# A change to a kernel

A Trainium2 kernel in raw Bass. Each change is traced through the code before it is run; then its result is given, and at the end why.

## The inputs

From the reference program:

~~~python
D_MODEL = 1024
BATCH = 1
SEQ = 256
DEPTH = 2
PLE_DIM = 256
NORM_EPS = 1e-6
N_EVEN = (DEPTH + 1) // 2
N_ODD = DEPTH // 2
CHUNK = 64
MIX_WIDTH = D_MODEL
GLA_HEADS = 4
GLA_DV = MIX_WIDTH // (2 * GLA_HEADS)
GLA_DK = GLA_DV // 2
GLA_GATE_RANK = 16
GLA_GATE_NORM = 16.0
RET_HEADS = 4
RET_DV = MIX_WIDTH // (2 * RET_HEADS)
RET_DK = RET_DV // 2
ROPE_BASE = 10000.0
EVEN_SPLIT_SIZES = (GLA_HEADS * GLA_DK, GLA_HEADS * GLA_DK, GLA_HEADS * GLA_DV, GLA_HEADS * GLA_DV, GLA_GATE_RANK, RET_HEADS * RET_DK, RET_HEADS * RET_DK, RET_HEADS * RET_DV, RET_HEADS * RET_DV)
EVEN_PROJ = sum(EVEN_SPLIT_SIZES)
POOL_WINDOWS = (2, 4, 8, 16)
POOL_GROUPS = 4
POOL_WIDTH = MIX_WIDTH // 2
POOL_GROUP_WIDTH = POOL_WIDTH // POOL_GROUPS
S5_H = 16
S5_P = 64
S5_WIDTH = MIX_WIDTH - POOL_WIDTH
S5_GROUPS = S5_WIDTH // S5_H
DT_MIN = 1e-3
DT_MAX = 1e-1
PEER_HEADS = 8
PEER_NKEYS = 128
PEER_EXPERTS = PEER_NKEYS * PEER_NKEYS
PEER_TOPK = 16
PEER_DKEY = 256
PEER_BLOCK = 128
~~~

The reference program's inputs, by name, type and shape:

~~~text
x: float32 [1, 256, 1024]
p: float32 [2, 1, 256, 256]
positions: int32 [256]
norm_mix_w: float32 [2, 1024]
norm_ffn_w: float32 [2, 1024]
norm_ple_w: float32 [2, 1024]
final_norm_w: float32 [1024]
ev_w_in: float32 [1, 1024, 3088]
ev_gla_w_up: float32 [1, 16, 256]
ev_gla_b_up: float32 [1, 256]
ev_gla_norm_w: float32 [1, 128]
ev_ret_norm_w: float32 [1, 512]
ev_w_out: float32 [1, 1024, 1024]
od_w_in: float32 [1, 1024, 1024]
od_pool_w: float32 [1, 4, 128, 128]
od_pool_scale: float32 [1, 512]
od_s5_a_re: float32 [1, 32, 64]
od_s5_a_im: float32 [1, 32, 64]
od_s5_log_dt: float32 [1, 32]
od_s5_b_re: float32 [1, 32, 64, 16]
od_s5_b_im: float32 [1, 32, 64, 16]
od_s5_c_re: float32 [1, 32, 16, 64]
od_s5_c_im: float32 [1, 32, 16, 64]
od_s5_d: float32 [1, 32, 16]
od_s5_w_glu: float32 [1, 512, 512]
od_s5_b_glu: float32 [1, 512]
od_w_out: float32 [1, 1024, 1024]
peer_w_q: float32 [2, 1024, 2048]
peer_sub_keys: float32 [2, 8, 2, 128, 128]
peer_u: float32 [2, 16384, 1024]
peer_v: float32 [2, 16384, 1024]
ple_w_proj: float32 [2, 256, 1024]
ple_w_gate: float32 [2, 1024, 1024]
~~~

## The kernel

This version passes the check below. Parts that the changes do not touch are left out, as marked.

~~~python
from contextlib import ExitStack
import numpy as np
import concourse.bass as bass
from concourse import mybir
ALU = mybir.AluOpType
ACT = mybir.ActivationFunctionType
F32 = mybir.dt.float32
F32R = mybir.dt.float32r
I32 = mybir.dt.int32
U32 = mybir.dt.uint32
AX_X = mybir.AxisListType.X
P = 128
SEQ = 256
NB = SEQ // P
D = 1024
DC = D // P
DEPTH = 2
EPS = 1e-6
CHUNK = 64
HEADS = 8
HD = 64
PAIRS = HEADS // 2
GATE_RANK = 16
GATE_NORM = 16.0
NKEYS = 128
TOPK = 16
PH = 8
HP = 2 * PH
PLE = 256
S5_TILES = 16
AHEAD = 36
NG = SEQ // 4
WINDOWS = (2, 4, 8, 16)
TWO_PI = 2.0 * np.pi
ROUND = 1.5 * 2.0 ** 23
# ... lines 36 to 38 left out
PI_LOW = 3.1415925
LOWEST = -3.4e38
OUTPUTS = []
def plan_outputs():
    def add(taker, *names):
        OUTPUTS.extend((n, taker) for n in names)
    def transposed(site):
        add("dve", *[f"xnT{site}.{i}" for i in range(4)])
    def peer(layer):
        add("act", *[f"q{layer}.{i}" for i in range(8)])
        add("act", *[f"scores{layer}.{i}" for i in range(8)])
        add("act", *[f"routes{layer}.{i}" for i in range(2)])
    def ple(layer):
        add("act", *[f"gate{layer}.{i}" for i in range(4)])
        add("dve", *[f"ple{layer}.{i}" for i in range(4)])
# ... lines 54 to 71 left out
    for half in range(2):
# ... lines 73 to 81 left out
NUMBER = {name: n for n, (name, _) in enumerate(OUTPUTS)}
RANK = {name: sum(t == taker for _, t in OUTPUTS[:n]) for n, (name, taker) in enumerate(OUTPUTS)}
CONST = {}
def constants():
# ... lines 86 to 89 left out
    scale = HD ** -0.5
# ... lines 91 to 99 left out
    parts = [
        ("ident", np.eye(P)), ("iota", np.tile(p, (P, 1))), ("iota16", np.tile(p[:16], (P, 1))),
        ("gend", gend), ("kdec", kdec), ("freq", np.tile(freq, (P, 1))),
        ("retmask", retmask.reshape(P, -1)), ("qdec", qdec.reshape(P, -1)), ("starts", np.tile(starts, (P, 1))),
        ("time", np.tile(t, (P, 1))),
# ... lines 105 to 109 left out
    count = np.stack([1.0 / np.minimum(t + 1.0, w) for w in WINDOWS])
    return (np.concatenate([a for _, a in parts], axis=1).astype(np.float32),
            np.tile(count.reshape(1, -1), (P, 1)).astype(np.float32))
NCONST = constants()[0].shape[1]
COL = {}
# ... lines 115 to 118 left out
NCOL = sum(w for _, w in COL.values())
SITES = ("mix0", "ffn0", "ple0", "mix1", "ffn1", "ple1")
def program(nc, consts, counts, cols, rows, pos, x, pT, w_even, w_ra, w_up, w_out0, w_odd, w_pool, s5_b, s5_c,
            w_glu, w_out1, w_q, keys, u_tab, v_tab, w_ple, w_gate, out):
    with ExitStack() as ctx:
        def sb(name, shape, dt=F32):
            return ctx.enter_context(nc.sbuf_tensor(name, shape, dt))
        def sem(name):
            return ctx.enter_context(nc.semaphore(name))
        banks = [ctx.enter_context(nc.psum_tensor(f"bank{i}", [P, 512], F32)) for i in range(8)]
        big = sb("big", [P, 32768])
        raw = sb("raw", [P, 4096])
# ... lines 131 to 136 left out
        routesT = sb("routesT", [P, 3, SEQ])
        small = sb("small", [P, 600])
        def C(name):
            a, b = CONST[name]
            return cst[:, a:b]
        def K(name, i=0, n=None):
            a, w = COL[name]
            return col[:, a + i:a + (i + n if n else w)]
        def region(base, a, n):
            return base[:, a:a + n]
# ... lines 147 to 159 left out
        s_odd = sem("w_odd_loaded")
        s_s5 = sem("s5_loaded")
        s_late = sem("glu_pool_loaded")
        s_u = [sem(f"u_loaded{i}") for i in range(2)]
        s_v = [sem(f"v_loaded{i}") for i in range(2)]
        s_out = sem("out_stored")
        pe_out = sem("pe_output")
        taken = {"act": sem("act_took"), "dve": sem("dve_took")}
# ... lines 168 to 190 left out
        s_best = sem("best_minus_max")
        s_exp = sem("best_exp")
        s_route = sem("routes_ready")
        s_ab = sem("onehot_ready")
        s_wps = sem("w_psum_ready")
        s_wsb = sem("w_ready")
        s_wmul = sem("w_times_hidden")
        s_xh = sem("x_high_ready")
        s_xl = sem("x_low_ready")
        s_uh = sem("u_high_ready")
        s_ul = sem("u_low_ready")
        s_uused = sem("u_halves_used")
        s_vh = sem("v_high_ready")
        s_vl = sem("v_low_ready")
        s_vused = sem("v_halves_used")
# ... lines 206 to 220 left out
        count = {}
        def done(eng, ins, s):
            count[s] = count.get(s, 0) + 1
            ins.then_inc(s, 1)
            eng.wait_ge(s, count[s])
        def took(eng, ins, who):
            done(eng, ins, taken[who])
        def output(pe, name):
            n = NUMBER[name]
            if n >= 8:
                before, taker = OUTPUTS[n - 8]
                pe.wait_ge(taken[taker], RANK[before] + 1)
            return banks[n % 8]
        def arrive(eng, name):
            eng.wait_ge(pe_out, NUMBER[name] + 1)
            return banks[NUMBER[name] % 8]
        def ready(eng, name):
            eng.wait_ge(taken[dict(OUTPUTS)[name]], RANK[name] + 1)
        wring = [region(big, 4096 * i, 4096).rearrange("p (c n) -> p c n", c=DC) for i in range(3)]
        at = [12288]
        def place(n):
            a = at[0]
            at[0] += n
            assert at[0] <= 32768, at[0]
            return region(big, a, n)
# ... lines 246 to 248 left out
        QT = place(1024).rearrange("p (q t) -> p q t", q=PAIRS)
        KT = place(1024).rearrange("p (q t) -> p q t", q=PAIRS)
        QI = place(1024).rearrange("p (q t) -> p q t", q=PAIRS)
        KI = place(1024).rearrange("p (b f) -> p b f", b=NB)
        Vf = place(2048)
        V = Vf.rearrange("p (b f) -> p b f", b=NB)
        MT = Vf.rearrange("p (c t) -> p c t", c=DC)
        SGf = place(2048)
        SG = SGf.rearrange("p (b f) -> p b f", b=NB)
        qrf = place(2048)
        QKB = qrf[:, 0:1024].rearrange("p (b f) -> p b f", b=NB)
        ROT = qrf[:, 1024:2048].rearrange("p (b f) -> p b f", b=NB)
        SQ = qrf
        ST = place(1024).rearrange("p (b h i) -> p b h i", b=NB, h=HEADS)
        STATE = place(1536).rearrange("p (n q e) -> p n q e", n=3, q=PAIRS)
        Of = place(2048)
        O = Of.rearrange("p (b f) -> p b f", b=NB)
# ... lines 266 to 275 left out
        SGL = region(big, 2560, 1024).rearrange("p (c t) -> p c t", c=4)
        PM = region(big, 3584, 1024).rearrange("p (c t) -> p c t", c=4)
        P1 = region(big, 4608, 1024).rearrange("p (c t) -> p c t", c=4)
        P2 = region(big, 5632, 1024).rearrange("p (c t) -> p c t", c=4)
        INV = region(big, 6656, 1024).rearrange("p (c t) -> p c t", c=4)
        cosE = region(big, 8192, 2048).rearrange("p (j t) -> p j t", j=8)
        sinE = region(big, 10240, 2048).rearrange("p (j t) -> p j t", j=8)
        VS = region(big, 12288, 4096)
        YS = region(big, 16384, 4096)
        WS = region(big, 20480, 4096)
# ... lines 286 to 288 left out
        UC = region(big, 27648, 1024).rearrange("p (c t) -> p c t", c=4)
        UD = region(big, 28672, 1024).rearrange("p (c t) -> p c t", c=4)
        MT1 = region(big, 29696, 2048).rearrange("p (c t) -> p c t", c=DC)
        Z = region(big, 31744, 1024).rearrange("p (c t) -> p c t", c=4)
        YD = SGL
        wq = region(big, 0, 16384).rearrange("p (c n) -> p c n", c=DC)
        qT = region(big, 16384, 4096).rearrange("p (g t) -> p g t", g=HP)
        SC = region(big, 20480, 4096).rearrange("p (b g k) -> p b g k", b=NB, g=HP)
        keysT = region(big, 24576, 2048).rearrange("p (g k) -> p g k", g=HP)
        CAND = region(big, 26624, 2048).rearrange("p (h c) -> p h c", h=PH)
        EQ = region(big, 28672, 2048)
        tk = [region(big, 30720 + 256 * i, 256) for i in range(8)]
        W = big[:, :].rearrange("p (b t) -> p b t", t=SEQ)
        OH = xnT[:, :, :].rearrange("p c t -> p (c t)").rearrange("p (b w t k) -> p b w t k", b=2, w=2, t=4)
        PF = [xnT[:, i, :] for i in range(2)]
        xh = halves[:, 0:2048].rearrange("p (c t) -> p c t", c=DC)
        xl = halves[:, 2048:4096].rearrange("p (c t) -> p c t", c=DC)
        uh, ul, vh, vl = [[halves[:, 4096 + 1024 * k + 512 * i:4608 + 1024 * k + 512 * i] for i in range(2)]
                          for k in range(4)]
        ph, pl = [[halves[:, 8192 + 512 * k + 256 * i:8448 + 512 * k + 256 * i] for i in range(2)] for k in range(2)]
        halves_of = [(uh, ul), (vh, vl)]
        uraw = [raw[:, 1024 * i:1024 * i + 1024] for i in range(2)]
        vraw = [raw[:, 2048 + 1024 * i:3072 + 1024 * i] for i in range(2)]
        wgate = region(big, 0, 8192).rearrange("p (c n) -> p c n", c=DC)
        wple = region(big, 8192, 2048).rearrange("p (c n) -> p c n", c=2)
        pTs = region(big, 10240, 512).rearrange("p (c t) -> p c t", c=2)
        GT = region(big, 12288, 2048).rearrange("p (b f) -> p b f", b=NB)
        def sm(i, n):
            return small[:, i:i + n]
        def over_b(eng, body, start, stop):
            pairs = (stop - start) // 2
            with eng.Fori(0, pairs) as it:
                for k in range(2):
                    body(it * 2 + (start + k), it + (start + k) // 2, (start + k) % 2)
            if (stop - start) % 2:
                body(stop - 1, (stop - 1) // 2, (stop - 1) % 2)
        def after(eng, s, value):
            if not isinstance(value, int) or value > 0:
                eng.wait_ge(s, value)
        block = ctx.enter_context(nc.Block())
        @block.sync
        def _(sp):
            sp.dma_start(h[:, :, :], x).then_inc(s_x, 16)
            sp.dma_start(cst[:, :], consts).then_inc(s_const, 16)
            sp.dma_start(col[:, :], cols).then_inc(s_const, 16)
            sp.dma_start(posi[:, :], pos).then_inc(s_const, 16)
            sp.dma_start(wra, w_ra).then_inc(s_wra, 16)
            sp.dma_start(wup, w_up).then_inc(s_up, 16)
            for g in range(3):
                sp.dma_start(wring[g], w_even[g]).then_inc(s_win[g], 16)
            sp.dma_start(mix_row, rows[:, 0:D]).then_inc(s_row, 16)
            for g in range(3, 6):
                sp.wait_ge(pe_out, NUMBER[("kaT", "va.1", "ga.1")[g - 3]] + 1)
                sp.dma_start(wring[g % 3], w_even[g]).then_inc(s_win[g % 3], 16)
            for i in range(2):
                sp.wait_ge(pe_out, NUMBER[("qkb.1", "vb.1")[i]] + 1)
                sp.dma_start(wout0[i], w_out0[:, 4 * i:4 * i + 4, :]).then_inc(s_wout, 16)
            for layer in range(DEPTH):
                if layer:
                    sp.wait_ge(taken["dve"], RANK["ple0.3"] + 1)
                    sp.dma_start(wodd, w_odd).then_inc(s_odd, 16)
                    sp.dma_start(s5b, s5_b).then_inc(s_s5, 16)
                    sp.dma_start(s5c, s5_c).then_inc(s_s5, 16)
                    sp.dma_start(wout1[0], w_out1[:, 0:4, :]).then_inc(s_wout, 16)
                    sp.wait_ge(pe_out, NUMBER["udT.1"] + 1)
                    sp.dma_start(wglu, w_glu).then_inc(s_late, 16)
                    sp.dma_start(wpool, w_pool).then_inc(s_late, 16)
                    sp.dma_start(INV, counts).then_inc(s_late, 16)
                    sp.wait_ge(s_xst, 2)
                    sp.dma_start(wout1[1], w_out1[:, 4:8, :]).then_inc(s_wout, 16)
                sp.wait_ge(pe_out, NUMBER[f"mix{layer}.3"] + 1)
                for q in range(2):
                    sp.dma_start(wq[:, 4 * q:4 * q + 4, :], w_q[layer, :, 4 * q:4 * q + 4, :]).then_inc(s_wq, 16)
                sp.dma_start(keysT, keys[layer]).then_inc(s_keys, 16)
                for s in range(2):
                    sp.dma_start(uraw[s], u_tab[layer, s]).then_inc(s_u[s], 16)
                    sp.dma_start(vraw[s], v_tab[layer, s]).then_inc(s_v[s], 16)
                b0 = NKEYS * layer
                def load_u(b, s):
                    sp.wait_ge(s_ul, b * 2 + (2 * b0 - 2))
                    sp.dma_start(uraw[s], u_tab[layer, bass.ds(b, 1)].rearrange("o p n -> p (o n)")).then_inc(s_u[s], 16)
                def load_v(b, s):
                    sp.wait_ge(s_vl, b * 2 + (2 * b0 - 2))
                    sp.dma_start(vraw[s], v_tab[layer, bass.ds(b, 1)].rearrange("o p n -> p (o n)")).then_inc(s_v[s], 16)
                def load_both(b, h_, s):
                    load_u(b + 1, 1 - s)
                    load_v(b, s)
                over_b(sp, lambda b, h_, s: load_u(b, s), 2, AHEAD + 2)
                over_b(sp, lambda b, h_, s: load_v(b, s), 2, AHEAD + 1)
                over_b(sp, load_both, AHEAD + 1, NKEYS - 1)
                load_v(NKEYS - 1, 1)
                sp.wait_ge(s_p, NKEYS * (layer + 1))
                sp.dma_start(wgate, w_gate[layer]).then_inc(s_ple, 16)
                sp.dma_start(wple, w_ple[layer]).then_inc(s_ple, 16)
                sp.dma_start(pTs, pT[layer]).then_inc(s_ple, 16)
            sp.dma_start(final_row, rows[:, D:2 * D]).then_inc(s_row, 16)
            sp.wait_ge(s_fin, 2)
            sp.dma_start(out, xs).then_inc(s_out, 16)
            sp.wait_ge(s_out, 16)
        @block.tensor
        def _(pe):
            def emit(name, ins):
                ins.then_inc(pe_out, 1)
            def transpose_norm(site):
                for i in range(4):
                    B, c0 = i // 2, 4 * (i % 2)
                    pe.wait_ge(s_xs, 2 * site + B + 1)
                    o = output(pe, f"xnT{site}.{i}")
                    for c in range(4):
                        last = pe.transpose(o[:, c * P:(c + 1) * P], xs[:, B, (c0 + c) * P:(c0 + c + 1) * P], ident)
                    emit(f"xnT{site}.{i}", last)
                ready(pe, f"xnT{site}.3")
            def product(o, pairs):
                for i, (a, b) in enumerate(pairs):
                    last = pe.matmul(o, a, b, start=(i == 0), stop=(i == len(pairs) - 1))
                return last
            def tokens_by(name, lhs, rhs, n=DC):
                for i in range(4):
                    B, hf = i // 2, i % 2
                    o = output(pe, f"{name}.{i}")
                    emit(name, product(o[:, :], [(lhs[:, c, B * P:(B + 1) * P], rhs(c)[:, 512 * hf:512 * hf + 512])
                                                 for c in range(n)]))
# ... lines 411 to 478 left out
                def dst(p, hh):
                    return o[CHUNK * p:CHUNK * p + CHUNK, P * (hh % 4):P * (hh % 4) + P]
# ... lines 481 to 507 left out
            for layer in range(DEPTH):
# ... lines 509 to 577 left out
                def hidden(b, s, bank_free, hi=uh, lo=ul):
                    after(pe, bank_free, b + (b0 - 1))
                    for half in range(2):
                        pe.wait_ge(s_ul, b * 2 + (2 * b0 + half + 1))
                        for c in range(4):
                            u_hi, u_lo = [u[half][:, c * P:(c + 1) * P] for u in (hi, lo)]
                            x_hi, x_lo = xh[:, 4 * half + c, :], xl[:, 4 * half + c, :]
                            pe.matmul(banks[s][:, 0:SEQ], u_lo, x_hi, start=(half == 0 and c == 0), stop=False)
                            pe.matmul(banks[s][:, 0:SEQ], u_hi, x_lo, start=False, stop=False)
                            last = pe.matmul(banks[s][:, 0:SEQ], u_hi, x_hi, start=False, stop=(half == 1 and c == 3))
                        last.then_inc(s_uused, 1)
                def gated(b, s, first=False, final=False, hi=vh, lo=vl):
                    pe.wait_ge(s_p, b + (b0 + 1))
                    for hf in range(2):
                        pe.wait_ge(s_vl, b * 2 + (2 * b0 + hf + 1))
                        for B in range(NB):
                            acc = banks[4 + 2 * B + hf][:, :]
                            p_hi, p_lo = [x[s][:, B * P:(B + 1) * P] for x in (ph, pl)]
                            pe.matmul(acc, p_lo, hi[hf], start=first, stop=False, skip_group_check=True)
                            pe.matmul(acc, p_hi, lo[hf], start=False, stop=False, skip_group_check=True)
                            last = pe.matmul(acc, p_hi, hi[hf], start=False, stop=final, skip_group_check=True)
                        last.then_inc(s_vused, 1)
                ready(pe, f"scores{layer}.7")
                pe.wait_ge(s_xl, layer + 1)
                for b in range(2):
                    hidden(b, b, s_gelu, *halves_of[b])
                over_b(pe, lambda b, h_, s: hidden(b, s, s_gelu, *halves_of[s]), 2, AHEAD)
                pe.wait_ge(s_gelu, b0 + AHEAD)
                for B in range(NB):
                    pe.wait_ge(s_route, NB * layer + B + 1)
# ... lines 608 to 610 left out
                    emit("routes", last)
                ready(pe, f"routes{layer}.1")
                def gate_group(g, k, first):
                    pe.wait_ge(s_ab, g + (NG * layer + 1))
                    if not first:
                        pe.wait_ge(s_wmul, g + (NG * layer - 3))
                    for t in range(4):
                        last = pe.matmul(banks[k][:, P * t:P * t + P], OH[:, k % 2, 0, t, :], OH[:, k % 2, 1, t, :],
                                         start=True, stop=True)
                    last.then_inc(s_wps, 1)
                for g in range(4):
                    gate_group(g, g, True)
                with pe.Fori(1, NG // 4) as it:
                    for k in range(4):
                        gate_group(it * 4 + k, k, False)
                pe.wait_ge(s_wmul, NG * (layer + 1))
                gated(0, 0, True, False, *halves_of[0])
                over_b(pe, lambda b, h_, s: gated(b, s, False, False, *halves_of[s]), 1, AHEAD - 1)
                def both(b, h_, s):
                    hidden(b + 1, 1 - s, s_p)
                    gated(b, s)
# ... lines 632 to 639 left out
        def _(act):
            def step(ins):
                done(act, ins, a_step)
            def copy_out(name, dst, src=None, func=ACT.Copy, **kw):
                o = arrive(act, name)
                took(act, act.activation(dst, (o[:, :] if src is None else src(o)), func, **kw), "act")
            def norm_rstd(site):
                act.wait_ge(s_var, site + 1)
                done(act, act.activation(sm(4, 2), sm(2, 2), ACT.Sqrt), s_rstd)
# ... lines 649 to 692 left out
            for layer in range(DEPTH):
                if layer:
# ... lines 695 to 711 left out
                    for half in range(2):
                        act.wait_ge(s_ang, half + 1)
                        ang = YS[:, 0:2048]
                        act.activation(sinE.rearrange("p j t -> p (j t)"), ang, ACT.Sin).then_inc(s_sin, 1)
                        act.activation(cosE.rearrange("p j t -> p (j t)"), ang, ACT.Sin, scale=0.5).then_inc(s_sin, 1)
                    ready(act, "ys.1")
                    done(act, act.activation(Z.rearrange("p c t -> p (c t)"), YD.rearrange("p c t -> p (c t)"),
# ... lines 719 to 730 left out
                if layer:
                    act.wait_ge(s_uused, 2 * NKEYS * layer)
                done(act, act.activation(xh, xnT[:, :, :], ACT.Copy), s_xh)
                for m in range(8):
                    copy_out(f"q{layer}.{m}", qT[:, 2 * m:2 * m + 2, :].rearrange("p g t -> p (g t)"))
                for i in range(8):
                    B, g0 = i // 4, 4 * (i % 4)
                    copy_out(f"scores{layer}.{i}", SC[:, B, g0:g0 + 4, :].rearrange("p g k -> p (g k)"))
                b0 = NKEYS * layer
                def high(b, h_, s, raws, loaded, parts, signal, used, back=1):
                    act.wait_ge(loaded[s], h_ * 16 + (8 * b0 + 16))
                    for half in range(2):
                        after(act, used, b * 2 + (2 * b0 + half + 1 - 2 * back))
                        act.activation(parts[half], raws[s][:, 512 * half:512 * half + 512], ACT.Copy).then_inc(signal, 1)
                def high_u(b, h_, s):
                    high(b, h_, s, uraw, s_u, uh, s_uh, s_uused)
                def high_v(b, h_, s):
                    high(b, h_, s, vraw, s_v, vh, s_vh, s_vused)
                def high_u_ahead(b, h_, s):
                    high(b, h_, s, uraw, s_u, halves_of[s][0], s_uh, s_uused, 2)
                def high_v_ahead(b, h_, s):
                    high(b, h_, s, vraw, s_v, halves_of[s][0], s_vh, s_vused, 2)
                def gelu(b, s, dst):
                    act.wait_ge(s_uused, b * 2 + (2 * b0 + 2))
                    act.activation(dst, banks[s][:, 0:SEQ], ACT.Gelu).then_inc(s_gelu, 1)
                def ahead(b, h_, s):
                    high_u_ahead(b + 1, h_ + s, 1 - s)
                    gelu(b, s, big[:, bass.ds(b * SEQ, SEQ)])
                act.wait_ge(pe_out, NUMBER[f"q{layer}.7"] + 1)
                high_u_ahead(0, 0, 0)
                for b in range(2):
                    ahead(b, 0, b)
                over_b(act, ahead, 2, AHEAD - 1)
                gelu(AHEAD - 1, (AHEAD - 1) % 2, big[:, (AHEAD - 1) * SEQ:AHEAD * SEQ])
                act.wait_ge(s_best, NB * (layer + 1))
                done(act, act.activation(tk[4], tk[4], ACT.Exp), s_exp)
                for B in range(NB):
                    o = arrive(act, f"routes{layer}.{B}")
                    took(act, act.activation(routesT[:, :, B * P:(B + 1) * P],
                                             o[:, 0:384].rearrange("p (k t) -> p k t", k=3), ACT.Copy), "act")
                with act.Fori(0, NG // 4) as it:
                    for k in range(4):
                        act.wait_ge(s_wps, it * 4 + (NG * layer + k + 1))
                        act.activation(W[:, AHEAD:NKEYS, bass.ds(it * 16 + 4 * k, 4)],
                                       banks[k][:, :].rearrange("p (t b) -> p b t", t=4)[:, AHEAD:NKEYS, :],
                                       ACT.Copy).then_inc(s_wsb, 1)
                for b in range(2):
                    high_v_ahead(b, 0, b)
                over_b(act, high_v_ahead, 2, AHEAD - 1)
                act.wait_ge(s_vused, 2 * b0 + 2 * (AHEAD - 1))
                high_u(AHEAD, AHEAD // 2, 0)
                high_v_ahead(AHEAD - 1, AHEAD // 2 - 1, 1)
                def gelu_v(b, h_, s):
                    gelu(b, s, banks[s][:, 0:SEQ])
                    high_v(b, h_, s)
                def u_gelu_v(b, h_, s):
                    high_u(b + 1, h_ + s, 1 - s)
                    gelu_v(b, h_, s)
# ... lines 789 to 795 left out
        def _(pool):
            for B in range(NB):
                ready(pool, f"sT.{B}")
                for p in range(2):
                    v = ST[CHUNK * p:CHUNK * p + CHUNK, B, 0:4, :]
                    done(pool, pool.affine_select(out=v, in_=v, compare_op=ALU.is_ge, fill=0.0, base=0,
                                                  pattern=[[0, 4], [1, CHUNK]], channel_multiplier=-1), s_masked_p)
            for layer in range(DEPTH):
                def low_u(b, h_, s):
                    for half in range(2):
                        pool.wait_ge(s_uh, b * 2 + (2 * NKEYS * layer + half + 1))
                        hi, lo = halves_of[s]
                        pool.tensor_tensor(lo[half], uraw[s][:, 512 * half:512 * half + 512], hi[half].bitcast(F32),
                                           ALU.subtract).then_inc(s_ul, 1)
                over_b(pool, low_u, 0, AHEAD)
        @block.vector
        def _(dve):
            def step(ins):
                done(dve, ins, v_step)
            def bcast(ap, shape, axis):
                return ap.unsqueeze(axis).to_broadcast(shape)
            def norm_scale(site):
                for B in range(NB):
                    step(dve.tensor_tensor_reduce(xs[:, B, :], h[:, B, :], h[:, B, :], 1.0, 0.0, ALU.mult, ALU.add,
                                                  sm(B, 1)))
                step(dve.tensor_scalar(sm(0, 2), sm(0, 2), 1.0 / D, EPS, ALU.mult, ALU.add))
                done(dve, dve.reciprocal(sm(2, 2), sm(0, 2)), s_var)
                dve.wait_ge(s_rstd, site + 1)
            def norm(site):
                norm_scale(site)
                for B in range(NB):
                    done(dve, dve.tensor_scalar(xs[:, B, :], h[:, B, :], sm(4 + B, 1), None, ALU.mult), s_xs)
                for i in range(4):
                    B, c0 = i // 2, 4 * (i % 2)
                    o = arrive(dve, f"xnT{site}.{i}")
                    w = K(SITES[site], c0, 4)
                    took(dve, dve.tensor_tensor(xnT[:, c0:c0 + 4, B * P:(B + 1) * P],
                                                o[:, :].rearrange("p (c t) -> p c t", c=4),
                                                bcast(w, [P, 4, P], 2), ALU.mult), "dve")
            def add_to_h(name):
                for i in range(4):
                    o = arrive(dve, f"{name}.{i}")
                    hv = h[:, i // 2, 512 * (i % 2):512 * (i % 2) + 512]
                    took(dve, dve.tensor_tensor(hv, hv, o[:, :], ALU.add), "dve")
            def reduce_angle(ang, k):
                step(dve.tensor_scalar(k, ang, 1.0 / TWO_PI, ROUND, ALU.mult, ALU.add))
                step(dve.tensor_scalar(k, k, -ROUND, None, ALU.add))
                for c in (C1, C2, C3):
                    step(dve.scalar_tensor_tensor(out=ang, in0=k, scalar=-c, in1=ang, op0=ALU.mult, op1=ALU.add))
                return dve.tensor_scalar(ang, ang, PI_LOW, -PI_LOW, ALU.min, ALU.max)
# ... lines 846 to 953 left out
            for layer in range(DEPTH):
# ... lines 955 to 989 left out
                    def angles(half):
                        a3 = YS[:, 0:2048].rearrange("p (j t) -> p j t", j=8)
                        step(dve.tensor_tensor(a3, bcast(C("time"), [P, 8, SEQ], 1),
                                               bcast(sm(132 + 8 * half, 8), [P, 8, SEQ], 2), ALU.mult))
                        done(dve, reduce_angle(YS[:, 0:2048], YS[:, 2048:4096]), s_ang)
# ... lines 995 to 1107 left out
                def onehots(g, k, first):
                    if not first:
                        dve.wait_ge(s_wps, g + (NG * layer - 1))
                    for t in range(4):
                        dve.tensor_scalar(OH[:, k % 2, 0, t, :], iota, routesT[:, 0, bass.ds(g * 4 + t, 1)],
                                          routesT[:, 2, bass.ds(g * 4 + t, 1)], ALU.is_equal, ALU.mult)
                    dve.tensor_tensor(OH[:, k % 2, 1, :, :], bcast(iota, [P, 4, NKEYS], 1),
                                      bcast(routesT[:, 1, bass.ds(g * 4, 4)], [P, 4, NKEYS], 2),
                                      ALU.is_equal).then_inc(s_ab, 1)
                def times_hidden(g, k):
                    dve.wait_ge(s_wsb, g + (NG * layer + 1))
                    wv = W[:, 0:AHEAD, bass.ds(g * 4, 4)]
                    dve.tensor_tensor(wv, banks[k][:, :].rearrange("p (t b) -> p b t", t=4)[:, 0:AHEAD, :], wv,
                                      ALU.mult).then_inc(s_wmul, 1)
# ... lines 1122 to 1130 left out
                    times_hidden(g, g % 4)
                b0 = NKEYS * layer
                dve.wait_ge(s_wmul, NG * (layer + 1))
                def low(b, s, raws, hi, lo, from_act, signal):
                    for half in range(2):
                        dve.wait_ge(from_act, b * 2 + (2 * b0 + half + 1))
                        dve.tensor_tensor(lo[half], raws[s][:, 512 * half:512 * half + 512], hi[half].bitcast(F32),
                                          ALU.subtract).then_inc(signal, 1)
                def two_parts(b, s, src):
                    dve.tensor_copy(ph[s], src).then_inc(s_pf, 1)
                    dve.wait_ge(s_pf, b + (b0 + 1))
                    dve.tensor_tensor(pl[s], src, ph[s].bitcast(F32), ALU.subtract).then_inc(s_p, 1)
                def stored(b, h_, s):
                    after(dve, s_vused, b * 2 + (2 * b0 - 2))
                    two_parts(b, s, W[:, bass.ds(b, 1), :].rearrange("p o t -> p (o t)"))
                    low(b, s, vraw, *halves_of[s], s_vh, s_vl)
                def gate_and_v(b, h_, s):
                    dve.wait_ge(s_gelu, b + (b0 + 1))
                    dve.wait_ge(s_vused, b * 2 + (2 * b0 - 2))
                    dve.tensor_tensor(PF[s], banks[s][:, 0:SEQ], W[:, bass.ds(b, 1), :].rearrange("p o t -> p (o t)"),
                                      ALU.mult).then_inc(s_pm, 1)
                    dve.wait_ge(s_pm, b + ((NKEYS - AHEAD) * layer - AHEAD + 1))
                    two_parts(b, s, PF[s])
                    low(b, s, vraw, vh, vl, s_vh, s_vl)
                def u_gate_v(b, h_, s):
                    low(b + 1, 1 - s, uraw, uh, ul, s_uh, s_ul)
                    gate_and_v(b, h_, s)
                for b in range(2):
                    stored(b, 0, b)
                over_b(dve, stored, 2, AHEAD - 1)
                low(AHEAD, 0, uraw, uh, ul, s_uh, s_ul)
                stored(AHEAD - 1, None, 1)
                over_b(dve, u_gate_v, AHEAD, NKEYS - 1)
                gate_and_v(NKEYS - 1, None, 1)
                dve.wait_ge(s_vused, 2 * NKEYS * (layer + 1))
                for i in range(4):
                    hv = h[:, i // 2, 512 * (i % 2):512 * (i % 2) + 512]
# ... lines 1168 to 1181 left out
def kernel(x, p, positions, norm_mix_w, norm_ffn_w, norm_ple_w, final_norm_w,
# ... lines 1183 to 1188 left out
    def arr(a):
        return np.asarray(a)
    def tiles(a):
        a = arr(a)
        return a.reshape(-1, P, a.shape[-1]).transpose(1, 0, 2)
    def column(a):
        return arr(a).reshape(-1, P).T
# ... lines 1196 to 1204 left out
    rows = np.concatenate([np.tile(arr(ev_gla_norm_w)[0], 4), arr(ev_ret_norm_w)[0], arr(final_norm_w)])
# ... lines 1206 to 1213 left out
    data = {
        "consts": consts, "counts": counts.reshape(P, 4, SEQ), "cols": cols, "rows": np.tile(rows, (P, 1)),
# ... lines 1216 to 1232 left out
    args = {n[3:]: nc.dram_tensor(n, a.shape, mybir.dt.from_np(a.dtype), kind="ExternalInput").ap()
            for n, a in data.items()}
    out = nc.dram_tensor("out", (1, SEQ, D), F32, kind="ExternalOutput").ap()
# ... lines 1236 to 1239 left out
~~~

## The check

Each version is built for the chip and then run in the instruction-level simulator with its race detector on. The run must end, and the outputs must be finite and agree with the reference within bounds. A version can fail by a data race, a semaphore race, a deadlock, NaN or inf, wrong values, a read of memory that it has not written, or a refusal by the build. The simulator fills memory that was never written with NaN and refuses most reads of bytes that still belong to an earlier tile.

## Change 1, to the kernel above

~~~diff
--- before.py
+++ after.py
@@ -28,7 +28,7 @@
 HP = 2 * PH
 PLE = 256
 S5_TILES = 16
-AHEAD = 36
+AHEAD = 40
 NG = SEQ // 4
 WINDOWS = (2, 4, 8, 16)
 TWO_PI = 2.0 * np.pi
@@ -160,8 +160,7 @@
         s_odd = sem("w_odd_loaded")
         s_s5 = sem("s5_loaded")
         s_late = sem("glu_pool_loaded")
-        s_u = [sem(f"u_loaded{i}") for i in range(2)]
-        s_v = [sem(f"v_loaded{i}") for i in range(2)]
+        s_raw = [sem(f"table_slot_loaded{i}") for i in range(4)]
         s_out = sem("out_stored")
         pe_out = sem("pe_output")
         taken = {"act": sem("act_took"), "dve": sem("dve_took")}
@@ -191,7 +190,11 @@
         s_best = sem("best_minus_max")
         s_exp = sem("best_exp")
         s_route = sem("routes_ready")
-        s_ab = sem("onehot_ready")
+        s_first = sem("first_onehots_ready")
+        s_second = sem("second_onehots_ready")
+        s_index = sem("second_indices_in_place")
+        s_last = sem("last_onehots_ready")
+        s_far = sem("last_distances_ready")
         s_wps = sem("w_psum_ready")
         s_wsb = sem("w_ready")
         s_wmul = sem("w_times_hidden")
@@ -307,21 +310,22 @@
                           for k in range(4)]
         ph, pl = [[halves[:, 8192 + 512 * k + 256 * i:8448 + 512 * k + 256 * i] for i in range(2)] for k in range(2)]
         halves_of = [(uh, ul), (vh, vl)]
-        uraw = [raw[:, 1024 * i:1024 * i + 1024] for i in range(2)]
-        vraw = [raw[:, 2048 + 1024 * i:3072 + 1024 * i] for i in range(2)]
+        slot = [raw[:, 1024 * i:1024 * i + 1024] for i in range(4)]
+        assert AHEAD % 4 == 0
+        LOADS = AHEAD // 4 * 2 + (NKEYS - AHEAD) // 2
         wgate = region(big, 0, 8192).rearrange("p (c n) -> p c n", c=DC)
         wple = region(big, 8192, 2048).rearrange("p (c n) -> p c n", c=2)
         pTs = region(big, 10240, 512).rearrange("p (c t) -> p c t", c=2)
         GT = region(big, 12288, 2048).rearrange("p (b f) -> p b f", b=NB)
         def sm(i, n):
             return small[:, i:i + n]
-        def over_b(eng, body, start, stop):
-            pairs = (stop - start) // 2
-            with eng.Fori(0, pairs) as it:
-                for k in range(2):
-                    body(it * 2 + (start + k), it + (start + k) // 2, (start + k) % 2)
-            if (stop - start) % 2:
-                body(stop - 1, (stop - 1) // 2, (stop - 1) % 2)
+        def over_b(eng, body, start, stop, n=2):
+            turns = (stop - start) // n
+            with eng.Fori(0, turns) as it:
+                for k in range(n):
+                    body(it * n + (start + k), it + (start + k) // n, (start + k) % n)
+            for b in range(start + turns * n, stop):
+                body(b, b // n, b % n)
         def after(eng, s, value):
             if not isinstance(value, int) or value > 0:
                 eng.wait_ge(s, value)
@@ -360,22 +364,29 @@
                 for q in range(2):
                     sp.dma_start(wq[:, 4 * q:4 * q + 4, :], w_q[layer, :, 4 * q:4 * q + 4, :]).then_inc(s_wq, 16)
                 sp.dma_start(keysT, keys[layer]).then_inc(s_keys, 16)
-                for s in range(2):
-                    sp.dma_start(uraw[s], u_tab[layer, s]).then_inc(s_u[s], 16)
-                    sp.dma_start(vraw[s], v_tab[layer, s]).then_inc(s_v[s], 16)
                 b0 = NKEYS * layer
+                def load(table, b, k, written, count):
+                    after(sp, written, count)
+                    sp.dma_start(slot[k], table[layer, bass.ds(b, 1)].rearrange("o p n -> p (o n)")).then_inc(s_raw[k], 16)
                 def load_u(b, s):
-                    sp.wait_ge(s_ul, b * 2 + (2 * b0 - 2))
-                    sp.dma_start(uraw[s], u_tab[layer, bass.ds(b, 1)].rearrange("o p n -> p (o n)")).then_inc(s_u[s], 16)
+                    load(u_tab, b, s, s_ul, b * 2 + (2 * b0 - 2))
                 def load_v(b, s):
-                    sp.wait_ge(s_vl, b * 2 + (2 * b0 - 2))
-                    sp.dma_start(vraw[s], v_tab[layer, bass.ds(b, 1)].rearrange("o p n -> p (o n)")).then_inc(s_v[s], 16)
+                    load(v_tab, b, 2 + s, s_vl, b * 2 + (2 * b0 - 2))
                 def load_both(b, h_, s):
                     load_u(b + 1, 1 - s)
                     load_v(b, s)
-                over_b(sp, lambda b, h_, s: load_u(b, s), 2, AHEAD + 2)
-                over_b(sp, lambda b, h_, s: load_v(b, s), 2, AHEAD + 1)
-                over_b(sp, load_both, AHEAD + 1, NKEYS - 1)
+                for b in range(4):
+                    load(u_tab, b, b, s_ul, 0)
+                over_b(sp, lambda b, h_, k: load(u_tab, b, k, s_ul, b * 2 + (2 * b0 - 6)), 4, AHEAD, 4)
+                for b in range(4):
+                    load(v_tab, b, b, s_ul, 2 * b0 + 2 * (AHEAD - 4 + b + 1))
+                over_b(sp, lambda b, h_, k: load(v_tab, b, k, s_vl, b * 2 + (2 * b0 - 6)), 4, AHEAD, 4)
+                load(u_tab, AHEAD, 0, s_vl, 2 * b0 + 2 * (AHEAD - 3))
+                load(u_tab, AHEAD + 1, 1, s_vl, 2 * b0 + 2 * (AHEAD - 2))
+                load(v_tab, AHEAD, 2, s_vl, 2 * b0 + 2 * (AHEAD - 1))
+                load_u(AHEAD + 2, 0)
+                load(v_tab, AHEAD + 1, 3, s_vl, 2 * b0 + 2 * AHEAD)
+                over_b(sp, load_both, AHEAD + 2, NKEYS - 1)
                 load_v(NKEYS - 1, 1)
                 sp.wait_ge(s_p, NKEYS * (layer + 1))
                 sp.dma_start(wgate, w_gate[layer]).then_inc(s_ple, 16)
@@ -611,7 +622,8 @@
                     emit("routes", last)
                 ready(pe, f"routes{layer}.1")
                 def gate_group(g, k, first):
-                    pe.wait_ge(s_ab, g + (NG * layer + 1))
+                    for rows_ready in (s_first, s_second, s_last):
+                        pe.wait_ge(rows_ready, g + (NG * layer + 1))
                     if not first:
                         pe.wait_ge(s_wmul, g + (NG * layer - 3))
                     for t in range(4):
@@ -737,30 +749,30 @@
                     B, g0 = i // 4, 4 * (i % 4)
                     copy_out(f"scores{layer}.{i}", SC[:, B, g0:g0 + 4, :].rearrange("p g k -> p (g k)"))
                 b0 = NKEYS * layer
-                def high(b, h_, s, raws, loaded, parts, signal, used, back=1):
-                    act.wait_ge(loaded[s], h_ * 16 + (8 * b0 + 16))
+                def high(b, k, turn, parts, signal, used, back):
+                    act.wait_ge(s_raw[k], turn * 16 + 16 * (LOADS * layer + 1))
                     for half in range(2):
                         after(act, used, b * 2 + (2 * b0 + half + 1 - 2 * back))
-                        act.activation(parts[half], raws[s][:, 512 * half:512 * half + 512], ACT.Copy).then_inc(signal, 1)
+                        act.activation(parts[half], slot[k][:, 512 * half:512 * half + 512], ACT.Copy).then_inc(signal, 1)
+                def high_u_ahead(b, q, k):
+                    high(b, k, q, halves_of[k % 2][0], s_uh, s_uused, 2)
+                def high_v_ahead(b, q, k):
+                    high(b, k, q + AHEAD // 4, halves_of[k % 2][0], s_vh, s_vused, 2)
                 def high_u(b, h_, s):
-                    high(b, h_, s, uraw, s_u, uh, s_uh, s_uused)
+                    high(b, s, h_, uh, s_uh, s_uused, 1)
                 def high_v(b, h_, s):
-                    high(b, h_, s, vraw, s_v, vh, s_vh, s_vused)
-                def high_u_ahead(b, h_, s):
-                    high(b, h_, s, uraw, s_u, halves_of[s][0], s_uh, s_uused, 2)
-                def high_v_ahead(b, h_, s):
-                    high(b, h_, s, vraw, s_v, halves_of[s][0], s_vh, s_vused, 2)
+                    high(b, 2 + s, h_, vh, s_vh, s_vused, 1)
                 def gelu(b, s, dst):
                     act.wait_ge(s_uused, b * 2 + (2 * b0 + 2))
                     act.activation(dst, banks[s][:, 0:SEQ], ACT.Gelu).then_inc(s_gelu, 1)
-                def ahead(b, h_, s):
-                    high_u_ahead(b + 1, h_ + s, 1 - s)
-                    gelu(b, s, big[:, bass.ds(b * SEQ, SEQ)])
+                def ahead(b, q, k):
+                    high_u_ahead(b + 1, q + (k + 1) // 4, (k + 1) % 4)
+                    gelu(b, k % 2, big[:, bass.ds(b * SEQ, SEQ)])
                 act.wait_ge(pe_out, NUMBER[f"q{layer}.7"] + 1)
                 high_u_ahead(0, 0, 0)
                 for b in range(2):
                     ahead(b, 0, b)
-                over_b(act, ahead, 2, AHEAD - 1)
+                over_b(act, ahead, 2, AHEAD - 1, 4)
                 gelu(AHEAD - 1, (AHEAD - 1) % 2, big[:, (AHEAD - 1) * SEQ:AHEAD * SEQ])
                 act.wait_ge(s_best, NB * (layer + 1))
                 done(act, act.activation(tk[4], tk[4], ACT.Exp), s_exp)
@@ -768,18 +780,36 @@
                     o = arrive(act, f"routes{layer}.{B}")
                     took(act, act.activation(routesT[:, :, B * P:(B + 1) * P],
                                              o[:, 0:384].rearrange("p (k t) -> p k t", k=3), ACT.Copy), "act")
-                with act.Fori(0, NG // 4) as it:
+                def last_tokens(g, k, before):
+                    row = OH[:, k % 2, 1, 2:4, :]
+                    if before:
+                        act.wait_ge(s_wps, g + (NG * layer - 1))
+                    for t in (2, 3):
+                        ins = act.activation(OH[:, k % 2, 1, t, :], C("iota"), ACT.Abs, scale=-1.0,
+                                             bias=routesT[:, 1, bass.ds(g * 4 + t, 1)])
+                    ins.then_inc(s_far, 1)
+                    if before:
+                        gates_out(g - 2, (k - 2) % 4)
+                    act.wait_ge(s_far, g + (NG * layer + 1))
+                    act.activation(row, row, ACT.Relu, scale=-1.0, bias=1.0).then_inc(s_last, 1)
+                def gates_out(g, k):
+                    act.activation(W[:, AHEAD:NKEYS, bass.ds(g * 4, 4)],
+                                   banks[k][:, :].rearrange("p (t b) -> p b t", t=4)[:, AHEAD:NKEYS, :],
+                                   ACT.Copy).then_inc(s_wsb, 1)
+                for g in range(4):
+                    last_tokens(g, g, g >= 2)
+                with act.Fori(1, NG // 4) as it:
                     for k in range(4):
-                        act.wait_ge(s_wps, it * 4 + (NG * layer + k + 1))
-                        act.activation(W[:, AHEAD:NKEYS, bass.ds(it * 16 + 4 * k, 4)],
-                                       banks[k][:, :].rearrange("p (t b) -> p b t", t=4)[:, AHEAD:NKEYS, :],
-                                       ACT.Copy).then_inc(s_wsb, 1)
+                        last_tokens(it * 4 + k, k, True)
+                for g in range(NG - 2, NG):
+                    act.wait_ge(s_wps, NG * layer + g + 1)
+                    gates_out(g, g % 4)
                 for b in range(2):
                     high_v_ahead(b, 0, b)
-                over_b(act, high_v_ahead, 2, AHEAD - 1)
+                over_b(act, high_v_ahead, 2, AHEAD - 1, 4)
                 act.wait_ge(s_vused, 2 * b0 + 2 * (AHEAD - 1))
                 high_u(AHEAD, AHEAD // 2, 0)
-                high_v_ahead(AHEAD - 1, AHEAD // 2 - 1, 1)
+                high_v_ahead(AHEAD - 1, AHEAD // 4 - 1, 3)
                 def gelu_v(b, h_, s):
                     gelu(b, s, banks[s][:, 0:SEQ])
                     high_v(b, h_, s)
@@ -801,13 +831,27 @@
                     done(pool, pool.affine_select(out=v, in_=v, compare_op=ALU.is_ge, fill=0.0, base=0,
                                                   pattern=[[0, 4], [1, CHUNK]], channel_multiplier=-1), s_masked_p)
             for layer in range(DEPTH):
-                def low_u(b, h_, s):
+                def low_u(b, q, k):
+                    hi, lo = halves_of[k % 2]
                     for half in range(2):
                         pool.wait_ge(s_uh, b * 2 + (2 * NKEYS * layer + half + 1))
-                        hi, lo = halves_of[s]
-                        pool.tensor_tensor(lo[half], uraw[s][:, 512 * half:512 * half + 512], hi[half].bitcast(F32),
+                        pool.tensor_tensor(lo[half], slot[k][:, 512 * half:512 * half + 512], hi[half].bitcast(F32),
                                            ALU.subtract).then_inc(s_ul, 1)
-                over_b(pool, low_u, 0, AHEAD)
+                over_b(pool, low_u, 0, AHEAD, 4)
+                ready(pool, f"routes{layer}.1")
+                def second(g, k, first):
+                    if not first:
+                        pool.wait_ge(s_wps, g + (NG * layer - 1))
+                    pool.tensor_copy(sm(460, 2), routesT[:, 1, bass.ds(g * 4, 2)]).then_inc(s_index, 1)
+                    pool.wait_ge(s_index, g + (NG * layer + 1))
+                    for t in range(2):
+                        ins = pool.tensor_scalar(OH[:, k % 2, 1, t, :], C("iota"), sm(460 + t, 1), None, ALU.is_equal)
+                    ins.then_inc(s_second, 1)
+                for g in range(4):
+                    second(g, g, g < 2)
+                with pool.Fori(1, NG // 4) as it:
+                    for k in range(4):
+                        second(it * 4 + k, k, False)
         @block.vector
         def _(dve):
             def step(ins):
@@ -1109,11 +1153,9 @@
                     if not first:
                         dve.wait_ge(s_wps, g + (NG * layer - 1))
                     for t in range(4):
-                        dve.tensor_scalar(OH[:, k % 2, 0, t, :], iota, routesT[:, 0, bass.ds(g * 4 + t, 1)],
-                                          routesT[:, 2, bass.ds(g * 4 + t, 1)], ALU.is_equal, ALU.mult)
-                    dve.tensor_tensor(OH[:, k % 2, 1, :, :], bcast(iota, [P, 4, NKEYS], 1),
-                                      bcast(routesT[:, 1, bass.ds(g * 4, 4)], [P, 4, NKEYS], 2),
-                                      ALU.is_equal).then_inc(s_ab, 1)
+                        ins = dve.tensor_scalar(OH[:, k % 2, 0, t, :], iota, routesT[:, 0, bass.ds(g * 4 + t, 1)],
+                                                routesT[:, 2, bass.ds(g * 4 + t, 1)], ALU.is_equal, ALU.mult)
+                    ins.then_inc(s_first, 1)
                 def times_hidden(g, k):
                     dve.wait_ge(s_wsb, g + (NG * layer + 1))
                     wv = W[:, 0:AHEAD, bass.ds(g * 4, 4)]
@@ -1131,19 +1173,20 @@
                     times_hidden(g, g % 4)
                 b0 = NKEYS * layer
                 dve.wait_ge(s_wmul, NG * (layer + 1))
-                def low(b, s, raws, hi, lo, from_act, signal):
+                def low(b, k, hi, lo, from_act, signal):
                     for half in range(2):
                         dve.wait_ge(from_act, b * 2 + (2 * b0 + half + 1))
-                        dve.tensor_tensor(lo[half], raws[s][:, 512 * half:512 * half + 512], hi[half].bitcast(F32),
+                        dve.tensor_tensor(lo[half], slot[k][:, 512 * half:512 * half + 512], hi[half].bitcast(F32),
                                           ALU.subtract).then_inc(signal, 1)
                 def two_parts(b, s, src):
                     dve.tensor_copy(ph[s], src).then_inc(s_pf, 1)
                     dve.wait_ge(s_pf, b + (b0 + 1))
                     dve.tensor_tensor(pl[s], src, ph[s].bitcast(F32), ALU.subtract).then_inc(s_p, 1)
-                def stored(b, h_, s):
+                def stored(b, q, k):
+                    s = k % 2
                     after(dve, s_vused, b * 2 + (2 * b0 - 2))
                     two_parts(b, s, W[:, bass.ds(b, 1), :].rearrange("p o t -> p (o t)"))
-                    low(b, s, vraw, *halves_of[s], s_vh, s_vl)
+                    low(b, k, *halves_of[s], s_vh, s_vl)
                 def gate_and_v(b, h_, s):
                     dve.wait_ge(s_gelu, b + (b0 + 1))
                     dve.wait_ge(s_vused, b * 2 + (2 * b0 - 2))
@@ -1151,15 +1194,15 @@
                                       ALU.mult).then_inc(s_pm, 1)
                     dve.wait_ge(s_pm, b + ((NKEYS - AHEAD) * layer - AHEAD + 1))
                     two_parts(b, s, PF[s])
-                    low(b, s, vraw, vh, vl, s_vh, s_vl)
+                    low(b, 2 + s, vh, vl, s_vh, s_vl)
                 def u_gate_v(b, h_, s):
-                    low(b + 1, 1 - s, uraw, uh, ul, s_uh, s_ul)
+                    low(b + 1, 1 - s, uh, ul, s_uh, s_ul)
                     gate_and_v(b, h_, s)
                 for b in range(2):
                     stored(b, 0, b)
-                over_b(dve, stored, 2, AHEAD - 1)
-                low(AHEAD, 0, uraw, uh, ul, s_uh, s_ul)
-                stored(AHEAD - 1, None, 1)
+                over_b(dve, stored, 2, AHEAD - 1, 4)
+                low(AHEAD, 0, uh, ul, s_uh, s_ul)
+                stored(AHEAD - 1, None, 3)
                 over_b(dve, u_gate_v, AHEAD, NKEYS - 1)
                 gate_and_v(NKEYS - 1, None, 1)
                 dve.wait_ge(s_vused, 2 * NKEYS * (layer + 1))
~~~

### Trace

1. Hunks in order.
- `AHEAD` 36→40: gelu results fill `big[:, 0:10240]`; `W` is split at row 40.
- `s_u`, `s_v` become `s_raw[0..3]`; `s_ab` becomes `s_first`, `s_second`, `s_index`, `s_last`, `s_far`.
- `slot[0..3]` over `raw`; `LOADS` = 10·2 + 88/2 = 64; `over_b` takes `n`.
- SP: new load schedule over four slots.
- PE `gate_group` waits on three semaphores.
- ACT: `high` re-indexed; `last_tokens` writes `OH[:, k%2, 1, 2:4]`; `gates_out` reads `banks[k]`.
- Pool: `low_u` by slot; `second` writes `sm(460, 2)` and `OH[:, k%2, 1, 0:2]`.
- DVE: `onehots` keeps side 0; `low` and `stored` by slot.

2. Load counts per slot. Each slot takes 10 u loads (b<40) and 10 v loads (b<40). Then u 40..127 go to slots 0/1, 44 each: u40→0, u41→1, u42→0, and `load_both` b=42..126 loads u43..127 to slot (b+1)%2. v 40..127 go to slots 2/3, 44 each. Every slot totals 64, equal to `LOADS`.

3. ACT waits on `s_raw`, layer 0. u b=5: from `ahead(4, 1, 0)`, turn 1, slot 1, wait 32, the second load. `over_b(act, ahead, 2, 39, 4)`: 9 turns cover 2..37, tail b=38 gives q=9, k=2, so u39 has turn 9, slot 3, wait 160. For b=3: q=0, k=3, next is turn 1, slot 0, which is u4. v0: turn 10, wait 176, the 11th load. `high_u(40, 20, 0)`: wait 336, the 21st load of slot 0, which is u40. u127: h_=63, wait 1024. v41: slot 3, h_=20, 21st load. Layer 1 adds 16·64. All match.

4. Does SP overwrite a slot still being read? u b waits `s_ul >= 2b-6`; `low_u(b-4)` ends at 2(b-4)+2 = 2b-6 and follows ACT's `s_uh`. v0 waits 2·37 = 74, the end of low u36 (slot 0); v3 waits 80, u39. v b≥4 waits `s_vl >= 2b-6`. u40 waits `s_vl` 74 (v36, slot 0), u41 76 (v37), v40 78 (v38, slot 2), v41 80 (v39). `load_u(42, 0)` waits `s_ul >= 82`, low u40. `load_v(42)` waits `s_vl >= 82`, v40 in slot 2. Each load waits for its slot's previous reader, so one DMA is in flight per `s_raw[k]`.

5. Layer 1's first four loads have count 0. They follow `sp.wait_ge(s_p, NKEYS * (layer + 1))` and the waits on `taken["dve"]` for `ple0.3`, which comes after DVE's `low` of v127 and its `s_vused` wait. Slots are free of layer 0's table reads.

6. Can the handover deadlock? SP order: u40 (`s_vl` 74), u41 (76), v40 (78), u42 (`s_ul` 82), v41 (`s_vl` 80). DVE does `stored` up to 38 (`s_vl` 78), `low(40)` (`s_ul` 82), `stored(39)` (80). ACT's `high_u(40)` needs u40, loaded after `s_vl` 74, and `s_vused >= 78`, gated 0..38. v39 was loaded earlier. No cycle.

7. One-hot rows and banks. `OH` has buffers k%2; ACT, Pool and DVE each wait `s_wps >= g-1`, so group g-2 has been read by PE before group g writes. `gates_out(g-2, (k-2)%4)` follows that same wait. DVE reads the bank after `s_wsb`, PE rewrites it after `s_wmul >= g-3`, so no two engines meet on a bank. `gates_out` covers groups 0..61 in `last_tokens` and 62, 63 in the tail, 64 in order. Relu waits `s_far >= g+1`; both Abs instructions precede the increment on a FIFO queue. relu(1-|idx-iota|) is 1 at a match and 0 elsewhere for integer indices.

8. First writes of `OH` (alias of `xnT`) by ACT and Pool. Pool waits `ready(pool, "routes.1")`, ACT has done `took` on both routes; the readers of `xnT` (q matmuls, `xh`, `xl`) precede that through `s_xl` and PE order. The first read of `routesT` on ACT follows `done`'s own wait. Closed.

9. Can the gate phase deadlock? PE g needs `s_last` g+1 and `s_wmul` g-3. ACT g needs `s_wps` g-1. `times_hidden(g)` needs `s_wsb` g+1, issued in `last_tokens(g+2)`, which needs `s_wps` g+1. The DVE loop interleaving `onehots` and `times_hidden` is left out (lines 1122 to 1130). With a lag of one to four groups, `onehots(g+1)` is not needed by `last_tokens(g+2)`'s `gates_out(g)`, which comes before the Relu; no cycle shows in the printed lines.

10. Pool's `sm(460, 2)`: written every group by `pool.tensor_copy(...).then_inc(s_index, 1)`, read as pointer scalar by two `tensor_scalar` after `pool.wait_ge(s_index, g+1)`. Read after write is closed. Is the next write ordered after those reads? Group 0 reads `sm(460..461)` and increments `s_second`. Group 1 has `first` true, so no wait at all stands before its copy. Group g≥2 waits `s_wps >= g-1`, which proves PE group g-2 and thus `s_second >= g-1`, covering the reads of group g-2, not of g-1. Pool never waits on `s_second`. So a single two-column buffer is rewritten with only program order on Pool behind the previous reads. The Trainium skill, "GPSIMD Engine Reference", says consecutive Pool instructions are no barrier between cores and that each core serves its own 16 partitions in turn; here the partitions match core to core, so silicon may be safe. Whether the detector accepts same-engine write after read, the Trainium skill does not say. The printed code guards such cases: `two_parts` rewrites `ph[s]` only after `s_vused`, and `high` after `used`. This pair has no semaphore edge on any schedule, first at g=1 of layer 0.

11. Legality. Pool operands `OH`, `C("iota")`, `sm`, `routesT` are all SBUF. ACT `Abs` with a register-offset `[P,1]` bias and `Relu` with `bias=1.0` are new forms; a builder refusal is possible but not shown. Other users of `small` are left out.

12. `AHEAD=40` overlap: gelu b writes `big[256b:256b+256]` up to 10240, inside `wq`, after ACT's wait for `q7`. `gates_out` writes `W` rows 40..127 over `tk`, `SC`, `CAND`, after routes, whose PE step waited `s_route`. `halves_of[k % 2]` equals PE's `halves_of[s]` by parity; 40 is even. Consistent.

13. Weighing. Counts, slots and banks close. The unguarded pair is Pool's copy into `sm(460, 2)` against the `tensor_scalar` reads of the group before, first for group 1 against group 0, present on every schedule. A build refusal of the new ACT or Pool forms would come earlier but is unsupported by the lines. Forecast: the detector reports a write-after-read race on `small`; a pass is the next most likely result if it treats Pool program order as sufficient.

Verdict before the run: it fails with a data race (chance of passing: 36 in 100).

### Result

The version failed with a data race.

~~~text
RaceCondition: Single-core race (core 0)
WRITE(small) without proper synchronization with prior op READ(small) which is Pool instruction #101, but this WRITE is only synchronized with Pool instructions through #100.
Prior Instruction I-4096 :  PL TensorScalarPtr wait:S[second_indices_in_place]>=1 out=[dt.float32@xnT_set+512:[[2048, 128], [1, 128]]] in=[dt.float32@cst_set+128:[[1206, 128], [1, 128]], dt.float32@small_set+460:[[600, 128], [1, 1]]] op0=AluOpType.is_equal reverse0=False op1=AluOpType.bypass reverse1=False apply_transpose=False is_tensor_scalar_addr=False is_scalar_tensor_tensor=False is_tensor_tensor_scan=False negate_second_output=False 
Current Instruction I-4098 :  PL TensorCopy out=[dt.float32@small_set+460:[[600, 128], [1, 2]]] in=[dt.float32@routesT_set+260:[[768, 128], [1, 2]]]  update:S[second_indices_in_place]++1
~~~

## Why change 1 failed

Another version passed the same check. Against the failing version (the hunks that bear on the fault; 3 others are left out):

~~~diff
--- before.py
+++ after.py
@@ -780,30 +780,28 @@
                     o = arrive(act, f"routes{layer}.{B}")
                     took(act, act.activation(routesT[:, :, B * P:(B + 1) * P],
                                              o[:, 0:384].rearrange("p (k t) -> p k t", k=3), ACT.Copy), "act")
-                def last_tokens(g, k, before):
-                    row = OH[:, k % 2, 1, 2:4, :]
+                def second_rows(g, k, before):
+                    rows_ = OH[:, k % 2, 1, :, :]
+                    act.wait_ge(s_far, g + (NG * layer + 1))
+                    act.activation(rows_, rows_, ACT.Abs).then_inc(s_near, 1)
                     if before:
                         act.wait_ge(s_wps, g + (NG * layer - 1))
-                    for t in (2, 3):
-                        ins = act.activation(OH[:, k % 2, 1, t, :], C("iota"), ACT.Abs, scale=-1.0,
-                                             bias=routesT[:, 1, bass.ds(g * 4 + t, 1)])
-                    ins.then_inc(s_far, 1)
-                    if before:
                         gates_out(g - 2, (k - 2) % 4)
-                    act.wait_ge(s_far, g + (NG * layer + 1))
-                    act.activation(row, row, ACT.Relu, scale=-1.0, bias=1.0).then_inc(s_last, 1)
+                    act.wait_ge(s_near, g + (NG * layer + 1))
+                    act.activation(rows_, rows_, ACT.Relu, scale=-1.0, bias=1.0).then_inc(s_second, 1)
                 def gates_out(g, k):
                     act.activation(W[:, AHEAD:NKEYS, bass.ds(g * 4, 4)],
                                    banks[k][:, :].rearrange("p (t b) -> p b t", t=4)[:, AHEAD:NKEYS, :],
                                    ACT.Copy).then_inc(s_wsb, 1)
                 for g in range(4):
-                    last_tokens(g, g, g >= 2)
+                    second_rows(g, g, g >= 2)
                 with act.Fori(1, NG // 4) as it:
                     for k in range(4):
-                        last_tokens(it * 4 + k, k, True)
+                        second_rows(it * 4 + k, k, True)
                 for g in range(NG - 2, NG):
                     act.wait_ge(s_wps, NG * layer + g + 1)
                     gates_out(g, g % 4)
+                act.preload_act_table(ACT.Gelu)
                 for b in range(2):
                     high_v_ahead(b, 0, b)
                 over_b(act, high_v_ahead, 2, AHEAD - 1, 4)
@@ -839,19 +837,19 @@
                                            ALU.subtract).then_inc(s_ul, 1)
                 over_b(pool, low_u, 0, AHEAD, 4)
                 ready(pool, f"routes{layer}.1")
-                def second(g, k, first):
+                def distances(g, k, first):
                     if not first:
                         pool.wait_ge(s_wps, g + (NG * layer - 1))
-                    pool.tensor_copy(sm(460, 2), routesT[:, 1, bass.ds(g * 4, 2)]).then_inc(s_index, 1)
-                    pool.wait_ge(s_index, g + (NG * layer + 1))
-                    for t in range(2):
-                        ins = pool.tensor_scalar(OH[:, k % 2, 1, t, :], C("iota"), sm(460 + t, 1), None, ALU.is_equal)
-                    ins.then_inc(s_second, 1)
-                for g in range(4):
-                    second(g, g, g < 2)
-                with pool.Fori(1, NG // 4) as it:
-                    for k in range(4):
-                        second(it * 4 + k, k, False)
+                    pool.tensor_tensor(OH[:, k % 2, 1, :, :], C("iota").unsqueeze(1).to_broadcast([P, 4, NKEYS]),
+                                       routesT[:, 1, bass.ds(g * 4, 4)].unsqueeze(2).to_broadcast([P, 4, NKEYS]),
+                                       ALU.subtract).then_inc(s_far, 1)
+                for g in range(2):
+                    distances(g, g, True)
+                with pool.Fori(0, NG // 4 - 1) as it:
+                    for k in range(2, 6):
+                        distances(it * 4 + k, k, False)
+                for g in range(NG - 2, NG):
+                    distances(g, g, False)
         @block.vector
         def _(dve):
             def step(ins):
~~~

The fault is the staging pair `sm(460, 2)` in Pool's `second`. I-4096 writes `xnT_set+512` (buffer 0, side 1, t=0), so it is group 0's first `pool.tensor_scalar`, reading `small_set+460` as pointer scalar. I-4098 reads `routesT_set+260` (256 + 4), so it is group 1's `pool.tensor_copy` into the same columns. Group 1 runs with `first` true and has no wait before its copy. Later groups wait `s_wps >= g-1`, which covers the reads of group g-2 only.

The rule comes from the message: program order on Pool does not count as ordering a write after an earlier read; a wait or an explicit drain must cover that read (#101, synchronized only through #100).

The repair's `distances` drops the staging buffer: one `pool.tensor_tensor` subtracts the broadcast `routesT` columns from iota, and `second_rows` finishes with `Abs` and `Relu`, chained by `s_far`, `s_near` and `s_second`. Pool's rewrite of an `OH` buffer waits on `s_wps`, which follows `s_second` of group g-2 as long as `gate_group` still waits on `s_second` (three hunks of the repair are not printed). That removes the pair rather than hiding it.

Likely only the checker objects (not run on a chip). The Trainium skill, "GPSIMD Engine Reference", says a core starts the next instruction after finishing its share, and both instructions start at partition 0 over 128 partitions, so the same core reads and then rewrites each partition.

The trace in hindsight. Step 10 decided it: it named the copy of group 1 against the reads of group 0 in layer 0, the pair in the message.

The result settles step 10's doubt: the detector rejects a Pool write after a Pool read with only program order between them. It also settles step 11: the build accepted `Abs` with a register-offset bias and Pool's `tensor_scalar`. Their values to the end were not run.

Step 9 rested on the left-out DVE loop, and step 11 on unseen users of `small`. Step 10's examples `two_parts` and `high` wait for PE readers, so they were weak support for a same-engine rule. The slot schedule of steps 2 to 6 recounts correctly (64 loads per slot).

To carry over. When a change adds a single staging buffer that one Pool loop writes and then reads each trip, check that the next trip's write waits on a semaphore covering the previous trip's reads. A wait sized for a double-buffered output lags one trip too far, and the peeled first trips may have no wait at all.
